# A change to a kernel

A Trainium2 kernel in raw Bass. Each change is traced through the code before it is run; then its result is given, and at the end why.

## The inputs

From the reference program:

~~~python
D_MODEL = 1024
BATCH = 1
SEQ = 256
DEPTH = 2
N_MIXERS = 2
N_RET_LAYERS = (DEPTH + 1) // 2
N_CONV_LAYERS = DEPTH // 2
RET_HEADS = D_MODEL // 256
RET_QK_DIM = D_MODEL // RET_HEADS
RET_V_DIM = 2 * D_MODEL // RET_HEADS
RET_CHUNK = 128
ROPE_BASE = 10000.0
CONV_WIDTH = 31
FF_DIM = 7 * D_MODEL // 2
N_EXPERTS = 8
TOP_K = 2
EPS = 1e-6
kernel_name = "hybrid_retention_conformer_moe"
_drawn_inputs = setup_inputs
def setup_inputs(seed: int = 0) -> dict:
    key = jax.random.key(seed)
    ks = jax.random.split(key, 20)
    f32 = jnp.float32
    D, F, E = D_MODEL, FF_DIM, N_EXPERTS
    ret_in = 2 * RET_HEADS * RET_QK_DIM + 2 * RET_HEADS * RET_V_DIM
    ret_v = RET_HEADS * RET_V_DIM
    def nrm(k, shape, fan_in):
        return jax.random.normal(k, shape, f32) * (fan_in ** -0.5)
    def gain(k, shape):
        return 1.0 + 0.02 * jax.random.normal(k, shape, f32)
    def bias(k, shape):
        return 0.02 * jax.random.normal(k, shape, f32)
    return {
        "x": jax.random.normal(ks[0], (BATCH, SEQ, D), f32),
        "positions": jnp.broadcast_to(jnp.arange(SEQ, dtype=jnp.int32)[None, :], (BATCH, SEQ)),
        "norm_mix_g": gain(ks[1], (DEPTH, D)),
        "norm_ffn_g": gain(ks[2], (DEPTH, D)),
        "final_norm_g": gain(ks[3], (D,)),
        "ret_w_in": nrm(ks[4], (N_RET_LAYERS, D, ret_in), D),
        "ret_w_out": nrm(ks[5], (N_RET_LAYERS, ret_v, D), ret_v),
        "conv_w_pw1": nrm(ks[6], (N_CONV_LAYERS, D, 2 * D), D),
        "conv_b_pw1": bias(ks[7], (N_CONV_LAYERS, 2 * D)),
        "conv_w_dw": nrm(ks[8], (N_CONV_LAYERS, CONV_WIDTH, D), CONV_WIDTH),
        "conv_b_dw": bias(ks[9], (N_CONV_LAYERS, D)),
        "conv_ln_g": gain(ks[10], (N_CONV_LAYERS, D)),
        "conv_ln_b": bias(ks[11], (N_CONV_LAYERS, D)),
        "conv_w_pw2": nrm(ks[12], (N_CONV_LAYERS, D, D), D),
        "conv_b_pw2": bias(ks[13], (N_CONV_LAYERS, D)),
        "ffn_w_gu": nrm(ks[14], (N_RET_LAYERS, D, 2 * F), D),
        "ffn_w_down": nrm(ks[15], (N_RET_LAYERS, F, D), F),
        "moe_w_router": nrm(ks[16], (N_CONV_LAYERS, D, E), D),
        "moe_w_gu": nrm(ks[17], (N_CONV_LAYERS, E, D, 2 * F), D),
        "moe_w_down": nrm(ks[18], (N_CONV_LAYERS, E, F, D), F),
    }
def setup_inputs(seed=0):
    import zlib
    import numpy as np
    out = dict(_drawn_inputs(seed))
    spreads = {}
    factors = {'final_norm_g': 9.07,
     'conv_b_pw1': 3.942,
     'conv_ln_g': 2.844,
     'conv_ln_b': 6.661,
     'conv_b_pw2': 4.827}
    for name, (base, spread) in spreads.items():
        noise = np.random.default_rng([zlib.crc32(name.encode()), seed]).standard_normal(out[name].shape)
        drawn = base * np.exp(spread * noise) if base else spread * noise
        out[name] = __import__('jax').numpy.asarray(drawn.astype(out[name].dtype))
    for name, factor in factors.items():
        out[name] = (out[name] * factor).astype(out[name].dtype)
    return out
~~~

## The kernel

This version passes the check below. Parts that the changes do not touch are left out, as marked.

~~~python
import numpy as np
import concourse.bass as bass
from concourse import mybir
from contextlib import ExitStack
SEQ, D, P = 256, 1024, 128
TILES = SEQ // P
HEADS, DQK, DV = 4, 256, 512
FF, NE = 3584, 8
TAPS = 31
EPS = 1e-6
BANK = 512
DC = D // P
RAW, SPLIT = 6, 3
# ... lines 14 to 20 left out
B_MOE = B_PW2 + 4
# ... lines 22 to 26 left out
HALF = P // 2
# ... lines 28 to 37 left out
def trunk(nc, x, positions, norm_mix_g, norm_ffn_g, final_norm_g, ret_w_in, ret_w_out, conv_w_pw1,
# ... lines 39 to 41 left out
    ALU, ACT, AX = mybir.AluOpType, mybir.ActivationFunctionType, mybir.AxisListType
    ctx = ExitStack()
    with ctx:
        ctx.enter_context(nc.allow_non_contiguous_dma(reason="small vectors"))
        cursor = [(nc.sbuf_base + 63) // 64 * 64]
        def at(name, shape, dt, where=None):
            size = int(np.prod(shape[1:])) * 4
            off = cursor[0] if where is None else where
            if where is None:
                cursor[0] += (size + 63) // 64 * 64
            assert off + size <= nc.sbuf_usable_end, (name, off + size)
            return nc.alloc_sbuf_tensor_at(name, shape, dt, offset=off)
# ... lines 54 to 56 left out
        res = at("res", [P, TILES, D], f32)
# ... lines 58 to 65 left out
        ident, earlier, ones, iota, fold, share = (mats[:, i, :] for i in range(6))
# ... lines 67 to 73 left out
        rstd = at("rstd", [P, 2], f32)
# ... lines 75 to 92 left out
        S = at("S", [P, 2, 384], f32, r_at + 8192)
# ... lines 94 to 126 left out
        hT32 = at("hT32", [P, DC, SEQ], f32, conv_at + 16384)
        m_at = conv_at + 24576
        yh = at("yh", [P, 2, D], f32r, m_at)
        yl = at("yl", [P, 2, D], f32r, m_at + 8192)
        spare = [at("spare0", [P, BLK], f32, m_at), at("spare1", [P, BLK], f32, conv_at + 8192),
                 at("spare2", [P, BLK], f32, m_at + 8192), at("spare3", [P, BLK], f32, conv_at + 16384)]
        ring = raw + spare
        onehot = at("onehot", [P, TILES, 2 * P], f32r, m_at + 16384)
        onehotT = at("onehotT", [P, 2, SEQ], f32r, m_at + 18432)
        identr = at("identr", [P, P], f32r, m_at + 20480)
        wr = at("wr", [P, DC, NE], f32, m_at + 20992)
        route = at("route", [P, NE * NE + 2 * NE], f32, m_at + 26048)
        perm = at("perm", [P, NE, NE], f32, m_at + 20992)
# ... lines 140 to 146 stand in the diff
        comb = at("comb", [P, TILES, NE + 1], f32, m_at + 23232)
        plan = at("plan", [P, 3, NE + 1], i32, m_at + 23360)
        planf = at("planf", [P, 6, NE], f32, m_at + 23488)
        slot = at("slot", [P, NE, 2 * TILES, 2], f32, m_at + 23680)
        zeros = at("zeros", [P, BANK], f32r, m_at + 24000)
        z_rows = nc.dram_tensor("z_rows", (SEQ + 1, D), f32, kind="Internal").ap()
        table = nc.dram_tensor("slot_table", (2 * NE * P, 1), f32, kind="Internal").ap()
        by_slot = table.rearrange("(p n) o -> p (n o)", p=P)
        xg = at("xg", [P, 4, D], f32, conv_at)
        fill = at("fill", [P, 2 * NE], f32, m_at + 21248)
        token = at("token", [P, 3], f32, m_at + 21312)
        row_of = at("row_of", [P, NE, 2], i32, m_at + 21376)
        mark = at("mark", [P, TILES, NE], f32, m_at + 21632)
        twice = at("twice", [P, NE], f32, m_at + 21696)
        both = at("both", [P, TILES], f32, m_at + 21760)
        cell = at("cell", [P, 2, TILES], f32, m_at + 21824)
        second = at("second", [P, 2, TILES], f32, m_at + 21888)
        address = at("address", [P, 2, TILES], i32, m_at + 21952)
        doubled = at("doubled", [P, NE, 2], f32, m_at + 22016)
        low = at("low", [P, NE, 2], f32, m_at + 22080)
        folded = at("folded", [P, NE, 2], f32, m_at + 22144)
# ... lines 168 to 176 left out
        X = [xx[:, :, 0, :], xx[:, :, 1, :], xb0, xb1]
        bank = [ctx.enter_context(nc.psum_tensor(f"bank{i}", [P, BANK], f32)) for i in range(8)]
        def sem(name):
            return ctx.enter_context(nc.semaphore(name))
# ... lines 181 to 186 left out
        L = {n: sem(f"ld_{n}") for n in ("x0", "x1", "pos", "gain0", "gain1", "gain2", "gain3", "gain4", "mats", "ident",
# ... lines 188 to 190 left out
        rstd_done = sem("rstd_done")
# ... lines 192 to 195 left out
        zT_done = sem("zT_done")
# ... lines 197 to 215 left out
        res_done = sem("res_done")
# ... lines 217 to 247 left out
        hT32_done = sem("hT32_done")
        hT32b_done = sem("hT32b_done")
        lg_ps = sem("lg_ps")
        lg_max = sem("lg_max")
        ex_done = sem("ex_done")
        sel_done = sem("sel_done")
        rank_ps = sem("rank_ps")
        plan_done = sem("plan_done")
        moe_set = sem("moe_set")
# ... lines 257 to 260 left out
        onehot_done = sem("onehot_done")
# ... lines 262 to 275 left out
        rows2_in = sem("rows2_in")
        side_rows_in = sem("side_rows_in")
        gate1_out = sem("gate1_out")
# ... lines 279 to 286 stand in the diff
        order_done = sem("order_done")
        sorted_done = sem("sorted_done")
        side_onehot_done = sem("side_onehot_done")
# ... lines 290 to 307 left out
        dve_seq = sem("dve_seq")
# ... lines 309 to 313 left out
        DOWN = [[bank[4], bank[5]], [bank[6], bank[7]]]
# ... lines 315 to 321 left out
        SCAT_LAST = [bank[0], bank[2], bank[4], bank[5]]
# ... lines 323 to 334 left out
        def landings(block, six=0):
# ... lines 336 to 339 left out
            count = block // RAW + 1 + split_in_two
# ... lines 341 to 366 left out
        def _(sp):
            for t in range(TILES):
                sp.dma_start(res[:, t, :], x[0, t * P:(t + 1) * P, :]).then_inc(L[f"x{t}"], 16)
            def load(base, src, six=0):
# ... lines 371 to 373 left out
                if before >= 0:
                    sp.wait_ge(lo_done, before + 1 + 6 * six)
                elif place == RAW:
                    sp.wait_ge(lnb_ps, 1)
# ... lines 378 to 384 stand in the diff
                return w[half * 512:(half + 1) * 512, bass.ds(col, BANK)].rearrange("(c p) n -> p c n", p=P)
            def rows(w, row):
                return w[bass.ds(row, 256), :].rearrange("(c p) n -> p c n", p=P)
            for n in range(12):
                for half in range(2):
                    load(2 * n + half, cols(ret_w_in[0], half, n * BANK))
                if n == 0:
                    sp.dma_start(posi[:, :], positions[0].rearrange("(t p) -> p t", p=P)).then_inc(L["pos"], 16)
                    sp.dma_start(freq[:, :], c_freq.partition_broadcast(P)).then_inc(L["freq"], 16)
                    for i, w in enumerate((conv_b_dw, conv_ln_g, conv_ln_b)):
                        sp.dma_start(small[i * DC:(i + 1) * DC, :], w[0].rearrange("(c p) -> c p", p=P)).then_inc(L["small"], 16)
                    sp.dma_start(small[3 * DC:5 * DC, :], conv_b_pw1[0].rearrange("(c p) -> c p", p=P)).then_inc(L["small"], 16)
                    sp.dma_start(small[5 * DC:6 * DC, :], norm_ffn_g[1].rearrange("(c p) -> c p", p=P)).then_inc(L["small"], 16)
# ... lines 398 to 414 left out
            for b in range(8):
                q, half = b // 2, b % 2
                sp.wait_ge(lo_done, B_PW1 + b - RAW + 1)
# ... lines 418 to 478 left out
            for t in range(TILES):
                for h in range(2):
                    sp.wait_ge(z_done, 16 + 2 * t + h + 1)
                    cols = slice(h * BANK, (h + 1) * BANK)
                    sp.dma_start(out[0, t * P:(t + 1) * P, cols], z[:, t, cols]).then_inc(out_done, 16)
            sp.wait_ge(out_done, 64)
        @block.gpsimd
        def _(pool):
# ... lines 487 to 490 left out
            def root(k):
                for t in range(TILES):
                    pool.wait_ge(ms_done, 2 * k + t + 1)
                    nc.gpsimd.tensor_tensor(rstd[:, t:t + 1], ms[:, t:t + 1], mhalf[:, 0:1], ALU.pow).then_inc(rstd_done, 1)
# ... lines 495 to 503 left out
            for g in range(GROUPS):
                nc.gpsimd.memset(phases[g][:, 0:PAD // 2], 0.0).then_inc(pad_set, 1)
# ... lines 506 to 512 stand in the diff
            nc.gpsimd.memset(tot[:, 2:3], 0.0).then_inc(scat_ps, 2)
            nc.gpsimd.memset(plan[:, 0:2, 0:1], 0).then_inc(moe_set, 1)
# ... lines 515 to 517 left out
            def build_onehot(dst, place):
                for h in range(2):
                    for n in range(2 * TILES):
                        at_ = n % 2 * P + h * HALF
# ... lines 522 to 524 left out
            seq = [0]
            def own(ins):
                seq[0] += 1
                ins.then_inc(pool_seq, 1)
                pool.wait_ge(pool_seq, seq[0])
# ... lines 530 to 535 left out
            for k in range(2):
                for t in range(TILES):
                    nc.gpsimd.indirect_dma_start(out=table, out_offset=bass.IndirectOffsetOnAxis(ap=address[:, k, t:t + 1], axis=0),
                                                 in_=token[:, t:t + 1], in_offset=None).then_inc(table_done, 16)
# ... lines 540 to 557 left out
            def later_plan():
# ... lines 559 to 565 left out
                nc.gpsimd.tensor_copy(plan[:, 0, 2:NE + 1], planf[:, 0, 1:NE]).then_inc(order_done, 1)
# ... lines 567 to 571 left out
            for h in range(2):
                nc.gpsimd.dma_start(flat[1][h * HALF:(h + 1) * HALF, :], by_slot[0:HALF, :]).then_inc(table_read, 16)
# ... lines 574 to 583 left out
            for place in range(1, SIDE):
# ... lines 585 to 594 left out
                build_onehot(onehot, place).then_inc(onehot_done, 1)
# ... lines 596 to 602 left out
        def _(act):
            seq = [0]
            def own(ins):
                seq[0] += 1
                ins.then_inc(act_seq, 1)
                act.wait_ge(act_seq, seq[0])
            act.dma_start(mats[:, 0, :], c_mats[:, 0, :]).then_inc(L["ident"], 16)
            act.dma_start(gains[0:1, 0, :], norm_mix_g[0:1, :]).then_inc(L["gain0"], 16)
            act.dma_start(mats[:, 1:6, :], c_mats[:, 1:6, :]).then_inc(L["mats"], 16)
            def squares(k, tiles=range(TILES)):
                for t in tiles:
                    if k == 0:
# ... lines 615 to 621 stand in the diff
                base, six = absolute(base, six)
                place = home(base, six)
                act.wait_ge(landed_in[place], 16 * landings(base, six) + 16 * six)
                if base >= SPLIT:
                    act.wait_ge(whi_read, base - SPLIT + 1 + 6 * six)
                    act.wait_ge(lo_done, base - SPLIT + 1 + 6 * six)
                nc.scalar.activation(whi[base % SPLIT][:, :], ring[place][:, :], ACT.Copy).then_inc(hi_done, 1)
            def xh_evac(k, tiles=range(TILES)):
                for t in tiles:
                    for q in range(2):
                        act.wait_ge(zT_done, 4 * k + 2 * t + q + 1)
                        nc.scalar.activation(xh[:, 4 * q:4 * q + 4, t, :],
                                             bank[2 * t + q][:, :].rearrange("p (c n) -> p c n", c=4),
                                             ACT.Copy).then_inc(xh_done, 1)
# ... lines 636 to 650 left out
            for n in range(1, 12):
                hi(2 * n)
                hi(2 * n + 1)
                if n == 1:
                    act.wait_ge(small_ps, 1)
                    nc.scalar.activation(smallT[:, :], bank[4][:, 256:304], ACT.Copy).then_inc(small_sb, 1)
                    nc.scalar.activation(wdwT[:, :], bank[4][:, 0:248], ACT.Copy).then_inc(small_sb, 1)
# ... lines 658 to 665 left out
            for h in range(HEADS):
                act.wait_ge(qkT_done, 2 * h + 1)
                nc.scalar.activation(qT[:, 2 * h:2 * h + 2, :], bank[QKT[2 * h]][:, :].rearrange("p (c n) -> p c n", c=2),
                                     ACT.Copy).then_inc(qTc, 1)
# ... lines 670 to 675 left out
            def oTh_evac(h):
                for t in range(TILES):
                    act.wait_ge(oT_ps, 2 * h + t + 1)
                    nc.scalar.activation(oTh[:, 4 * h:4 * h + 4, t * P:(t + 1) * P],
                                         bank[6 + t][:, :].rearrange("p (c n) -> p c n", c=4), ACT.Copy).then_inc(oTh_done, 1)
# ... lines 681 to 825 left out
            for t in range(TILES):
                act.wait_ge(lnr_done, 1)
                nc.scalar.activation(diag[:, t, :], ident, ACT.Copy, scale=lnv[:, 1, t:t + 1]).then_inc(lnd_done, 1)
            for c in range(DC):
                act.wait_ge(yn_done, c + 1)
                own(nc.scalar.activation(y[:, c, :], y[:, c, :], ACT.Silu, bias=smallT[:, 2 * DC + c:2 * DC + c + 1],
                                         scale=smallT[:, DC + c:DC + c + 1]))
                nc.scalar.activation(xh[:, c, :, :], y[:, c, :].rearrange("p (t n) -> p t n", t=TILES), ACT.Copy).then_inc(vh_done, 1)
# ... lines 834 to 854 stand in the diff
            nc.scalar.activation(warm[:, 0:1], smallT[:, 0:1], ACT.Silu)
            act.wait_ge(zn_done, 2)
            for t in range(TILES):
                act.dma_start(z_rows[t * P:(t + 1) * P, :], z[:, t, :]).then_inc(z_stored, 16)
            def xh_gathered(e, banks=bank):
                for q in range(2):
                    act.wait_ge(gather_ps, 2 * e + q + 1)
                    nc.scalar.activation(xh[:, 4 * q:4 * q + 4, 0, :], banks[q][:, :].rearrange("p (c n) -> p c n", c=4),
                                         ACT.Copy).then_inc(xeh_done, 1)
# ... lines 864 to 869 left out
            def ohT_evac(e, tiles):
                act.wait_ge(ohT_ps, e + 1)
                nc.scalar.activation(onehotT[:, 0:tiles, :],
                                     bank[6][:, 0:tiles * SEQ].rearrange("p (s n) -> p s n", s=tiles),
                                     ACT.Copy).then_inc(ohT_done, 1)
            def y_hi(used):
                act.wait_ge(pe_done, used)
                for n in range(2):
                    nc.scalar.activation(yh[:, 0, n * BANK:(n + 1) * BANK], DOWN[0][n][:, :], ACT.Copy).then_inc(yh_done, 1)
# ... lines 879 to 988 left out
            def turned(s, kind):
                if kind == FEW:
# ... lines 991 to 993 left out
                    nc.scalar.activation(up_sum, halves_of(bank[2])[0], ACT.Copy).then_inc(hid_done, 1)
# ... lines 995 to 1035 left out
            def side_y_hi():
                act.wait_ge(side_done, 1)
                act.wait_ge(tile1_free, 2 * MAINS)
                for n in range(2):
                    nc.scalar.activation(yh[:, 0, n * BANK:(n + 1) * BANK], SIDE_DOWN[0][n][:, :], ACT.Copy).then_inc(yh_done, 1)
                nc.scalar.activation(yh[:, 1, :], acc[:, :], ACT.Copy).then_inc(side_yh_done, 1)
# ... lines 1042 to 1048 left out
                    plain_step(s + 4 + j, kind, six + j)
                hidden_hi(s + STEPS, kind)
            def main_onehotT_out(i):
# ... lines 1052 to 1057 stand in the diff
                if part == 0:
                    few_front(e)
                for i in steps_of(part):
# ... lines 1061 to 1158 left out
        def _(dve):
            seq = [0]
            def own(ins):
                seq[0] += 1
                ins.then_inc(dve_seq, 1)
                dve.wait_ge(dve_seq, seq[0])
# ... lines 1165 to 1174 left out
            def normalise(k, t, halves=(0, 1)):
                dve.wait_ge(L[f"gain{k}"], 16)
                dve.wait_ge(rstd_done, 2 * k + t + 1)
                for h in halves:
                    cols = slice(h * BANK, (h + 1) * BANK)
# ... lines 1180 to 1195 left out
            def normalise_first(t):
                dve.wait_ge(gain_ps, 1)
                dve.wait_ge(rstd_done, t + 1)
                for h in range(2):
                    cols = slice(h * BANK, (h + 1) * BANK)
# ... lines 1201 to 1268 left out
            def head(h):
# ... lines 1270 to 1278 left out
                for t in range(TILES):
                    m = 2 * h + t
                    nc.vector.scalar_tensor_tensor(o[:, h, t, :], bank[OB[h] + t][:, :], mv[:, m, 0:1], sg[:, h, t, :],
                                                   ALU.subtract, ALU.mult).then_inc(o_free, 1)
            def oTl_evac(h):
                for t in range(TILES):
                    dve.wait_ge(oTh_done, 2 * h + t + 1)
                    nc.vector.tensor_tensor(oTl[:, 4 * h:4 * h + 4, t * P:(t + 1) * P],
                                            bank[6 + t][:, :].rearrange("p (c n) -> p c n", c=4),
                                            oTh[:, 4 * h:4 * h + 4, t * P:(t + 1) * P].bitcast(f32),
                                            ALU.subtract).then_inc(oTl_done, 1)
# ... lines 1290 to 1308 left out
            def residual(n, used, banks=DOWN):
                for t in range(TILES):
# ... lines 1311 to 1314 left out
                    for h in range(2):
                        cols = slice(h * BANK, (h + 1) * BANK)
                        last = nc.vector.tensor_tensor(res[:, t, cols], banks[t][h][:, :], res[:, t, cols], ALU.add)
                    last.then_inc(res_done, 1)
# ... lines 1319 to 1323 left out
            def add_banks(t, banks):
                for h in range(2):
                    cols = slice(h * BANK, (h + 1) * BANK)
                    last = nc.vector.tensor_tensor(res[:, t, cols], banks[t][h][:, :], res[:, t, cols], ALU.add)
# ... lines 1328 to 1334 stand in the diff
            lo(B_FFN)
            dve.wait_ge(half_down, 1)
            add_banks(0, DOWN_R)
            times_gain(1, 0)
            dve.wait_ge(pe_done, B_FFN)
            add_banks(1, DOWN_R)
            times_gain(1, 1)
# ... lines 1342 to 1371 left out
            def vl(c):
                dve.wait_ge(vh_done, c + 1)
                nc.vector.tensor_tensor(xl[:, c, :, :], y[:, c, :].rearrange("p (t n) -> p t n", t=TILES),
                                        xh[:, c, :, :].bitcast(f32), ALU.subtract).then_inc(vl_done, 1)
# ... lines 1376 to 1433 left out
            count = [0]
# ... lines 1435 to 1481 left out
            dve.wait_ge(L["wr"], 16)
# ... lines 1483 to 1485 left out
            for c in range(DC):
                nc.vector.tensor_tensor(y[:, c, :], y[:, c, :], bank[0][:, 0:SEQ], ALU.subtract).then_inc(yc_done, 1)
# ... lines 1488 to 1502 left out
            for t in range(TILES):
                last = nc.vector.tensor_tensor(res[:, t, :], res[:, t, :], bias2[:, :], ALU.add)
# ... lines 1505 to 1578 stand in the diff
                for q in range(2):
                    dve.wait_ge(xeh_done, 2 * e + q + 1)
# ... lines 1581 to 1586 stand in the diff
            more = w64[:, 0, 0, :].rearrange("p (a b) -> p a b", a=NE)
            tied = w64[:, 0, 1, :].rearrange("p (a b) -> p a b", a=NE)
            nc.vector.tensor_tensor(more, of_f, of_e, ALU.is_gt)
            own(nc.vector.tensor_tensor(tied, of_f, of_e, ALU.is_equal))
            own(nc.vector.tensor_tensor(tied, tied, before, ALU.mult))
            own(nc.vector.tensor_tensor(more, more, tied, ALU.add))
            own(nc.vector.reduce_sum(planf[:, 5, :], more, AX.X))
            own(nc.vector.tensor_tensor(perm[:, :, :], planf[:, 5, :].unsqueeze(1).to_broadcast([P, NE, NE]),
# ... lines 1595 to 1618 left out
            def y_lo(e):
                for n in range(2):
                    dve.wait_ge(yh_done, 2 * e + n + 1)
                    cols = slice(n * BANK, (n + 1) * BANK)
                    nc.vector.tensor_tensor(yl[:, 0, cols], DOWN[0][n][:, :], yh[:, 0, cols].bitcast(f32),
                                            ALU.subtract).then_inc(yl_done, 1)
            def y_lo2(n2):
                dve.wait_ge(y2h_done, n2 + 1)
                for n in range(2):
                    cols = slice(n * BANK, (n + 1) * BANK)
                    last = nc.vector.tensor_tensor(yl[:, 1, cols], DOWN[1][n][:, :], yh[:, 1, cols].bitcast(f32), ALU.subtract)
                last.then_inc(y2l_done, 1)
            def accumulate(e, banks=SCAT, share_at=None, halves=(0, 1)):
                for n in halves:
                    dve.wait_ge(scat_ps, 2 * e + n + 1)
                    for t in range(TILES):
                        cols = slice(n * BANK, (n + 1) * BANK)
# ... lines 1636 to 1639 left out
                        if n == 1:
                            last.then_inc(res_done, 1)
# ... lines 1642 to 1742 left out
            def side_sum(n):
                dve.wait_ge(acc_set, 1)
                dve.wait_ge(tile1_done, n)
                for h in range(2):
                    cols = slice(h * BANK, (h + 1) * BANK)
# ... lines 1748 to 1794 left out
            def side_y_lo():
                for n in range(2):
                    dve.wait_ge(yh_done, 2 * SIDE + n + 1)
                    cols = slice(n * BANK, (n + 1) * BANK)
                    nc.vector.tensor_tensor(yl[:, 0, cols], SIDE_DOWN[0][n][:, :], yh[:, 0, cols].bitcast(f32),
                                            ALU.subtract).then_inc(yl_done, 1)
                dve.wait_ge(side_yh_done, 1)
                nc.vector.tensor_tensor(yl[:, 1, :], acc[:, :], yh[:, 1, :].bitcast(f32), ALU.subtract).then_inc(side_yl_done, 1)
# ... lines 1803 to 1809 left out
                plain_step(s + 5, kind, six + 1)
                plain_step(s + 6, kind, six + 2, True)
            def row_addresses():
# ... lines 1813 to 1820 stand in the diff
                own(nc.vector.scalar_tensor_tensor(mark[:, :, :], ranks, 2.0 * NE, mark[:, :, :], ALU.mult, ALU.add))
                nc.vector.reduce_max(cell[:, 0, :], mark[:, :, :], AX.X)
                own(nc.vector.reduce_sum(both[:, :], mark[:, :, :], AX.X))
                own(nc.vector.tensor_tensor(cell[:, 1, :], both[:, :], cell[:, 0, :], ALU.subtract))
                own(nc.vector.tensor_scalar(second[:, :, :], cell[:, :, :], 2.0 * NE * (P + 1) + 0.5, 1.0 - 2.0 * NE * P,
                                            ALU.is_gt, ALU.mult))
                for t in range(TILES):
                    nc.vector.tensor_scalar(token[:, t:t + 1], token[:, 2:3], -1.0, P * (t + 1) - 1.0, ALU.mult, ALU.add)
# ... lines 1829 to 1931 left out
            for n in range(2):
                dve.wait_ge(yh_done, 2 * NE + n + 1)
                cols = slice(n * BANK, (n + 1) * BANK)
# ... lines 1935 to 1938 left out
            for t in range(TILES):
                dve.wait_ge(scat_ps, 2 * NE + t + 1)
                for n in range(2):
                    cols = slice(n * BANK, (n + 1) * BANK)
# ... lines 1943 to 1947 left out
        def _(pe):
# ... lines 1949 to 2312 left out
            for r in range(4):
# ... lines 2314 to 2326 left out
                for t in range(TILES):
                    for c in range(2):
                        for n in range(2):
                            last = nc.tensor.matmul(DOWN[t][n][:, :], xh[:, 2 * r + c, t, :],
                                                    wlo[base % SPLIT][:, c * D + n * BANK:c * D + (n + 1) * BANK],
                                                    start=False, stop=r == 3 and c == 1)
                    if r == 3 and t == 0:
# ... lines 2334 to 2368 stand in the diff
                    for t in range(TILES):
                        last = nc.tensor.matmul(dst, z[:, t, c * P:(c + 1) * P],
                                                onehot[:, t, tile * P:(tile + 1) * P].bitcast(f32),
# ... lines 2372 to 2382 left out
            def side_gather():
                pe.wait_ge(side_rows_in, 32)
                for c in range(DC):
                    for t in range(TILES):
                        at_ = c % 2 * SEQ + t * P
# ... lines 2388 to 2395 left out
            def scatter(e, tiles, banks=SCAT, back=onehotT, halves=(0, 1)):
                for n in halves:
                    cols = slice(n * BANK, (n + 1) * BANK)
# ... lines 2399 to 2429 left out
            def expert(e, need):
                six, done = STEPS * e, STEPS * e + STEPS
                pe.wait_ge(onehot_done, e + 1)
# ... lines 2433 to 2448 left out
                pe.wait_ge(res_done, 2 * e + 8)
# ... lines 2450 to 2479 left out
            pe.wait_ge(zn_done, TILES)
            pe.wait_ge(onehot0_done, 1)
# ... lines 2482 to 2488 stand in the diff
                expert(e, need)
            def plain_turn(dst, src):
                for c in range(4):
                    last = nc.tensor.transpose(dst[:, c * P:(c + 1) * P], src[:, c * P:(c + 1) * P], ident)
# ... lines 2493 to 2666 left out
            for t in range(TILES):
                for n in range(2):
                    dst, cols = SCAT_LAST[2 * t + n][:, :], slice(n * BANK, (n + 1) * BANK)
# ... lines 2670 to 2673 left out
def constants():
# ... lines 2675 to 2685 left out
    lg = np.log1p(-(2.0 ** (-5.0 - np.arange(HEADS, dtype=np.float64))))
# ... lines 2687 to 2695 left out
    route = np.concatenate([(e[None, :] < e[:, None]).reshape(-1), first, rank_at]).astype(f)
# ... lines 2697 to 2713 left out
~~~

## The check

Each version is built for the chip and then run in the instruction-level simulator with its race detector on. The run must end, and the outputs must be finite and agree with the reference within bounds. A version can fail by a data race, a semaphore race, a deadlock, NaN or inf, wrong values, a read of memory that it has not written, or a refusal by the build. The simulator fills memory that was never written with NaN and refuses most reads of bytes that still belong to an earlier tile.

## Change 1, to the kernel above

~~~diff
--- before.py
+++ after.py
@@ -140,7 +140,6 @@
         sorted4 = at("sorted4", [P, 4, NE], f32, m_at + 21504)
         lg = at("lg", [P, TILES, NE], f32, m_at + 21504)
         srt = at("srt", [P, TILES, 8], f32, m_at + 21568)
-        lgT = at("lgT", [NE, SEQ], f32, m_at + 21632)
         w64 = at("w64", [P, 2, TILES, 64], f32, m_at + 21632)
         rk = at("rk", [P, 8, TILES, NE], f32, m_at + 22656)
         tot = at("tot", [P, 4], f32, m_at + 23168)
@@ -279,8 +278,8 @@
         gate1_ps = sem("gate1_ps")
         onehot0_done = sem("onehot0_done")
         wr_done = sem("wr_done")
-        lgT_ps = sem("lgT_ps")
-        lgT_done = sem("lgT_done")
+        res_half = sem("res_half")
+        lg_sb = sem("lg_sb")
         tile1_done = sem("tile1_done")
         acc_set = sem("acc_set")
         side_done = sem("side_done")
@@ -378,7 +377,7 @@
                 elif place == RAW + 2:
                     sp.wait_ge(lo_done, B_MOE + 1)
                 elif place == RAW + 3:
-                    sp.wait_ge(lgT_ps, TILES)
+                    sp.wait_ge(lg_ps, TILES)
                 dst = ring[place][:, :].rearrange("p (c n) -> p c n", c=src.shape[1])
                 sp.dma_start(dst, src).then_inc(landed_in[place], 16)
             def cols(w, half, col):
@@ -506,7 +505,6 @@
             nc.gpsimd.memset(zeros[:, :].bitcast(f32), 0.0).then_inc(moe_set, 1)
             nc.gpsimd.memset(onehotT[:, :, :].bitcast(f32), 0.0).then_inc(moe_set, 1)
             nc.gpsimd.memset(comb[:, :, 0:1], 0.0).then_inc(moe_set, 1)
-            nc.gpsimd.memset(rk[:, 5, 0, :], 0.0).then_inc(moe_set, 1)
             nc.gpsimd.memset(fill[:, :], float(SEQ)).then_inc(fill_set, 1)
             nc.gpsimd.memset(tot[:, 0:1], 0.0).then_inc(yh_done, 2)
             nc.gpsimd.memset(tot[:, 1:2], 0.0).then_inc(yl_done, 2)
@@ -615,7 +613,10 @@
                         act.wait_ge(L[f"x{t}"], 16)
                         act.wait_ge(mhalf_set, 2)
                     else:
-                        act.wait_ge(res_done, 2 * (k - 1 if k < 4 else k - 1 + NE) + t + 1)
+                        if k == 3:
+                            act.wait_ge(res_half, 2 * t + 2)
+                        else:
+                            act.wait_ge(res_done, 2 * (k - 1 if k < 4 else k - 1 + NE) + t + 1)
                     dst = unread[:, t, :] if k == 1 else unread3[:, t, :] if k == 3 else z[:, t, :]
                     nc.scalar.activation(dst, res[:, t, :], ACT.Square, accum_out=ss[:, t:t + 1]).then_inc(ss_done, 1)
             def hi(base, six=0):
@@ -834,21 +835,18 @@
             hi(B_PW2 + 3)
             hi(B_MOE)
             hi(B_MOE + 1)
-            for t in range(TILES):
-                if t == 0:
-                    squares(3, (0,))
-                act.wait_ge(zT_done, 12 + 2 * t + 1)
-                nc.scalar.activation(hT32[:, 0:4, t * P:(t + 1) * P],
-                                     bank[2 * t][:, :].rearrange("p (c n) -> p c n", c=4), ACT.Copy).then_inc(hT32_done, 1)
-            squares(3, (1,))
-            for t in range(TILES):
-                act.wait_ge(lgT_ps, t + 1)
-                nc.scalar.activation(lgT[:, t * P:(t + 1) * P], bank[4 + t][0:NE, 0:P], ACT.Copy).then_inc(lgT_done, 1)
+            def hT32_evac(t, q):
+                act.wait_ge(zT_done, 12 + 2 * t + q + 1)
+                nc.scalar.activation(hT32[:, 4 * q:4 * q + 4, t * P:(t + 1) * P],
+                                     bank[2 * t + q][:, :].rearrange("p (c n) -> p c n", c=4), ACT.Copy).then_inc(hT32_done, 1)
+            hT32_evac(0, 0)
+            hT32_evac(0, 1)
+            hT32_evac(1, 1)
+            squares(3)
             for t in range(TILES):
                 act.wait_ge(z_done, 12 + 2 * t + 2)
                 act.wait_ge(rstd_done, 6 + t + 1)
                 nc.scalar.activation(z[:, t, :], z[:, t, :], ACT.Copy, scale=rstd[:, t:t + 1]).then_inc(zn_done, 1)
-            hi(B_MOE + 2)
             nc.scalar.activation(identr[:, :], ident, ACT.Copy).then_inc(identr_done, 1)
             act.wait_ge(lg_max, 1)
             nc.scalar.activation(rk[:, 0, :, :], rk[:, 7, :, :], ACT.Exp).then_inc(ex_done, 1)
@@ -1052,6 +1050,7 @@
                 act.wait_ge(ohT_ps, i + SOLO + 1)
                 nc.scalar.activation(onehotT[:, 0, :], bank[3][:, 0:SEQ], ACT.Copy).then_inc(ohT_done, 1)
             xh_gathered(0)
+            hi(B_MOE + 2)
             act.wait_ge(plan_done, 1)
             hi(B_MOE + 3)
             def part_few(e, part):
@@ -1328,7 +1327,10 @@
                 last.then_inc(res_done, 1)
             def times_gain(k, t):
                 dve.wait_ge(L[f"gain{k}"], 16)
-                dve.wait_ge(res_done, 2 * k - 1 + t)
+                if k == 3:
+                    dve.wait_ge(res_half, 2 * t + 2)
+                else:
+                    dve.wait_ge(res_done, 2 * k - 1 + t)
                 for h in range(2):
                     cols = slice(h * BANK, (h + 1) * BANK)
                     nc.vector.tensor_tensor(z[:, t, cols], res[:, t, cols], gains[:, k % 2, cols], ALU.mult).then_inc(z_done, 1)
@@ -1505,74 +1507,74 @@
             own(last)
             lo(B_MOE)
             lo(B_MOE + 1)
+            def add_halves(t):
+                for h in range(2):
+                    cols = slice(h * BANK, (h + 1) * BANK)
+                    last = nc.vector.tensor_tensor(res[:, t, cols], DOWN[t][h][:, :], res[:, t, cols], ALU.add)
+                    last.then_inc(res_half, 1)
             dve.wait_ge(half_down, 3)
-            add_banks(0, DOWN)
+            add_halves(0)
             dve.wait_ge(pe_done, B_MOE)
-            add_banks(1, DOWN)
+            add_halves(1)
+            dve.wait_ge(zT_done, 15)
+            nc.vector.tensor_copy(hT32[:, 0:4, P:SEQ],
+                                  bank[2][:, :].rearrange("p (c n) -> p c n", c=4)).then_inc(hT32b_done, 1)
+            times_gain(3, 0)
             mean_square(3, 0)
-            for t in range(TILES):
-                dve.wait_ge(zT_done, 12 + 2 * t + 2)
-                nc.vector.tensor_copy(hT32[:, 4:8, t * P:(t + 1) * P],
-                                      bank[2 * t + 1][:, :].rearrange("p (c n) -> p c n", c=4)).then_inc(hT32b_done, 1)
-            times_gain(3, 0)
+            times_gain(3, 1)
             mean_square(3, 1)
-            times_gain(3, 1)
+            nc.vector.tensor_scalar(twice[:, :], iota[:, 0:NE], 2.0, 1.0, ALU.mult, ALU.add)
+            nc.vector.reduce_sum(token[:, 2:3], earlier, AX.X)
             dve.wait_ge(L["route"], 16)
-            dve.wait_ge(lg_ps, 1)
-            for t in range(TILES):
-                dve.wait_ge(rstd_done, 6 + t + 1)
-                last = nc.vector.tensor_scalar(lg[:, t, :], bank[6][:, t * NE:(t + 1) * NE], rstd[:, t:t + 1], None, ALU.mult)
-            own(last)
+            dve.wait_ge(lg_ps, TILES)
+            own(nc.vector.tensor_copy(lg[:, :, :], bank[6][:, 0:TILES * NE].rearrange("p (t e) -> p t e", t=TILES)))
             before = route[:, 0:64].rearrange("p (a b) -> p a b", a=NE)
-            for t in range(TILES):
-                le = lg[:, t, :].unsqueeze(2).to_broadcast([P, NE, NE])
-                lf = lg[:, t, :].unsqueeze(1).to_broadcast([P, NE, NE])
-                nc.vector.tensor_tensor(w64[:, 0, t, :].rearrange("p (a b) -> p a b", a=NE), lf, le, ALU.is_gt)
-                last = nc.vector.tensor_tensor(w64[:, 1, t, :].rearrange("p (a b) -> p a b", a=NE), lf, le, ALU.is_equal)
-            own(last)
-            own(nc.vector.tensor_tensor(w64[:, 1, :, :], w64[:, 1, :, :],
+            pairs = [w64[:, i, :, :].rearrange("p t (a b) -> p t a b", a=NE) for i in range(2)]
+            own(nc.vector.tensor_tensor(pairs[0], lg[:, :, :].unsqueeze(2).to_broadcast([P, TILES, NE, NE]),
+                                        lg[:, :, :].unsqueeze(3).to_broadcast([P, TILES, NE, NE]), ALU.is_ge))
+            own(nc.vector.tensor_tensor(w64[:, 1, :, :], w64[:, 0, :, :],
                                         route[:, 0:64].unsqueeze(1).to_broadcast([P, TILES, 64]), ALU.mult))
-            own(nc.vector.tensor_tensor(w64[:, 0, :, :], w64[:, 0, :, :], w64[:, 1, :, :], ALU.add))
-            own(nc.vector.reduce_sum(rk[:, 1, :, :], w64[:, 0, :, :].rearrange("p t (a b) -> p t a b", a=NE), AX.X))
-            own(nc.vector.tensor_scalar(rk[:, 4, :, :], rk[:, 1, :, :], 1.5, None, ALU.is_lt))
-            nc.vector.tensor_copy(rk[:, 6, 0, :], rk[:, 4, 0, :])
-            nc.vector.tensor_tensor(rk[:, 6, 1, :], rk[:, 4, 0, :], rk[:, 4, 1, :], ALU.add).then_inc(sel_done, 1)
+            own(nc.vector.tensor_tensor(pairs[0], pairs[1], pairs[1].rearrange("p t a b -> p t b a"), ALU.subtract))
+            own(nc.vector.reduce_sum(rk[:, 1, :, :], pairs[0], AX.X))
+            nc.vector.scalar_tensor_tensor(rk[:, 4, :, :], rk[:, 1, :, :], NE - 2.5,
+                                           iota[:, 0:NE].unsqueeze(1).to_broadcast([P, TILES, NE]),
+                                           ALU.add, ALU.is_lt).then_inc(sel_done, 1)
             for t in range(TILES):
                 own(nc.vector.max(srt[:, t, :], lg[:, t, :]))
-                last = nc.vector.tensor_scalar(rk[:, 7, t, :], lg[:, t, :], srt[:, t, 0:1], None, ALU.subtract)
+                dve.wait_ge(rstd_done, 6 + t + 1)
+                last = nc.vector.tensor_scalar(rk[:, 7, t, :], lg[:, t, :], srt[:, t, 0:1], rstd[:, t:t + 1],
+                                               ALU.subtract, ALU.mult)
             last.then_inc(lg_max, 1)
             dve.wait_ge(rank_ps, 1)
+            dve.wait_ge(sel_done, 1)
             pref = bank[5][:, 0:TILES * NE].rearrange("p (t e) -> p t e", t=TILES)
             own(nc.vector.scalar_tensor_tensor(rk[:, 5, :, :], pref, 1.0, rk[:, 4, :, :], ALU.add, ALU.mult))
+            def first_rows(tile, h, places, base):
+                for t in range(TILES):
+                    at_ = tile * P + h * HALF
+                    last = nc.vector.tensor_scalar(onehot[:, t, at_:at_ + HALF], iota[:, base:base + HALF],
+                                                   places[:, t:t + 1], None, ALU.is_equal)
+                return last
+            first_place = rk[:, 5, :, 0]
+            folded_place = slot[:, 0, 0:2 * TILES:2, 1]
+            dve.wait_ge(rank_ps, 2)
+            nc.vector.tensor_scalar(planf[:, 3, 0:1], bank[5][:, 2 * NE:2 * NE + 1], HALF + 0.5, -float(HALF), ALU.is_gt,
+                                    ALU.mult).then_inc(dve_seq, 1)
+            seq[0] += 1
+            first_rows(0, 0, first_place, 1)
+            dve.wait_ge(dve_seq, seq[0])
+            own(nc.vector.tensor_scalar(folded_place, first_place, planf[:, 3, 0:1], None, ALU.add))
+            first_rows(0, 1, folded_place, 1).then_inc(onehot0_done, 1)
+            dve.wait_ge(moe_set, 4)
             for i in range(3):
-                last = nc.vector.tensor_scalar(planf[:, i, :], bank[5][:, 2 * NE:3 * NE], (i + 1) * HALF + 0.5, None, ALU.is_gt)
+                last = nc.vector.tensor_scalar(planf[:, i, 0:1], bank[5][:, 2 * NE:2 * NE + 1], (i + 1) * HALF + 0.5, None,
+                                               ALU.is_gt)
             own(last)
-            nc.vector.tensor_scalar(planf[:, 3, :], planf[:, 0, :], -float(HALF), HALF - 1.0, ALU.mult,
-                                    ALU.add).then_inc(res_done, 2)
-            last = nc.vector.tensor_tensor(planf[:, 4, :], planf[:, 1, :], planf[:, 2, :], ALU.subtract)
-            own(last)
-            own(nc.vector.tensor_scalar(planf[:, 4, :], planf[:, 4, :], float(HALF), -1.0 - P, ALU.mult, ALU.add))
-            dve.wait_ge(moe_set, 5)
-            for t in range(TILES):
-                place = rk[:, 5, t, :]
-                nc.vector.tensor_scalar(slot[:, 0:NE, 2 * t, 0], place, -1.0, None, ALU.add)
-                nc.vector.tensor_tensor(slot[:, 0:NE, 2 * t, 1], place, planf[:, 3, :], ALU.add)
-                nc.vector.tensor_scalar(slot[:, 0:NE, 2 * t + 1, 0], place, -1.0 - P, None, ALU.add)
-                last = nc.vector.tensor_tensor(slot[:, 0:NE, 2 * t + 1, 1], place, planf[:, 4, :], ALU.add)
-            own(last)
-            def first_onehot(tile):
-                for h in range(2):
-                    for t in range(TILES):
-                        at_ = tile * P + h * HALF
-                        last = nc.vector.tensor_scalar(onehot[:, t, at_:at_ + HALF], iota[:, h * HALF:(h + 1) * HALF],
-                                                       slot[:, 0, 2 * t + tile, h:h + 1], None, ALU.is_equal)
-                return last
-            first_onehot(0).then_inc(onehot0_done, 1)
-            first_onehot(1).then_inc(onehot_done, 1)
             count = bank[5][:, 2 * NE:3 * NE]
             nc.vector.tensor_copy(rk[:, 6, 0, :], count)
-            nc.vector.tensor_copy(rk[:, 6, 1, :], iota[:, 0:NE])
-            own(nc.vector.tensor_tensor(planf[:, 5, :], count, route[:, 64:64 + NE], ALU.add))
+            nc.vector.tensor_copy(rk[:, 6, 1, :], iota[:, 0:NE]).then_inc(res_done, 4)
+            own(nc.vector.tensor_tensor(planf[:, 4, 0:1], planf[:, 1, 0:1], planf[:, 2, 0:1], ALU.subtract))
+            nc.vector.tensor_tensor(planf[:, 5, :], count, route[:, 64:64 + NE], ALU.add)
             own(nc.vector.tensor_tensor(planf[:, 0, 0:1], planf[:, 0, 0:1], planf[:, 1, 0:1], ALU.add))
             nc.vector.tensor_tensor(plan[:, 0, 1:2], planf[:, 0, 0:1], planf[:, 2, 0:1], ALU.add).then_inc(plan_done, 1)
             def xl_gathered(e, banks=bank):
@@ -1581,6 +1583,12 @@
                     nc.vector.tensor_tensor(xl[:, 4 * q:4 * q + 4, 0, :], banks[q][:, :].rearrange("p (c n) -> p c n", c=4),
                                                    xh[:, 4 * q:4 * q + 4, 0, :].bitcast(f32), ALU.subtract).then_inc(xel_done, 1)
             xl_gathered(0)
+            second_place = slot[:, 0, 1:2 * TILES:2, :]
+            own(nc.vector.tensor_scalar(planf[:, 4, 0:1], planf[:, 4, 0:1], float(HALF), -1.0 - P, ALU.mult, ALU.add))
+            nc.vector.tensor_scalar(second_place[:, :, 0], first_place, -1.0 - P, None, ALU.add)
+            own(nc.vector.tensor_scalar(second_place[:, :, 1], first_place, planf[:, 4, 0:1], None, ALU.add))
+            first_rows(1, 0, second_place[:, :, 0], 0)
+            first_rows(1, 1, second_place[:, :, 1], HALF).then_inc(onehot_done, 1)
             lo(B_MOE + 2)
             of_e = planf[:, 5, :].unsqueeze(2).to_broadcast([P, NE, NE])
             of_f = planf[:, 5, :].unsqueeze(1).to_broadcast([P, NE, NE])
@@ -1813,8 +1821,6 @@
                 ranks = sorted4[:, 0:TILES, :]
                 nc.vector.tensor_scalar(doubled[:, :, 0], sorted4[:, 2, :], HALF + 0.5, None, ALU.is_lt)
                 nc.vector.tensor_scalar(doubled[:, :, 1], sorted4[:, 2, :], P + HALF + 0.5, None, ALU.is_lt)
-                nc.vector.tensor_scalar(twice[:, :], iota[:, 0:NE], 2.0, 1.0, ALU.mult, ALU.add)
-                nc.vector.reduce_sum(token[:, 2:3], earlier, AX.X)
                 own(nc.vector.tensor_scalar(mark[:, :, :], ranks, 0.5, None, ALU.is_gt))
                 own(nc.vector.tensor_tensor(mark[:, :, :], mark[:, :, :],
                                             twice[:, :].unsqueeze(1).to_broadcast([P, TILES, NE]), ALU.mult))
@@ -2334,35 +2340,39 @@
                         last.then_inc(half_down, 1)
                 last.then_inc(pe_done, 1)
             for t in range(TILES):
-                pe.wait_ge(res_done, 5 + t)
                 for c in range(DC):
+                    if c % 4 == 0:
+                        pe.wait_ge(res_half, 2 * t + c // 4 + 1)
                     last = nc.tensor.transpose(bank[2 * t + c // 4][:, c % 4 * P:(c % 4 + 1) * P],
                                                res[:, t, c * P:(c + 1) * P], ident)
                     if c % 4 == 3:
                         last.then_inc(zT_done, 1)
             pe.wait_ge(wr_done, 1)
             for t in range(TILES):
-                pe.wait_ge(hT32_done, t + 1)
-                pe.wait_ge(hT32b_done, t + 1)
                 for c in range(DC):
-                    last = nc.tensor.matmul(bank[4 + t][0:NE, 0:P], wr[:, c, :], hT32[:, c, t * P:(t + 1) * P],
+                    if c % 4 == 0:
+                        if t == 0:
+                            pe.wait_ge(hT32_done, c // 4 + 1)
+                        elif c == 0:
+                            pe.wait_ge(hT32b_done, 1)
+                        else:
+                            pe.wait_ge(hT32_done, 3)
+                    last = nc.tensor.matmul(bank[6][:, t * NE:(t + 1) * NE], hT32[:, c, t * P:(t + 1) * P], wr[:, c, :],
                                             start=c == 0, stop=c == DC - 1)
-                last.then_inc(lgT_ps, 1)
-            for t in range(TILES):
-                pe.wait_ge(lgT_done, t + 1)
-                last = nc.tensor.transpose(bank[6][:, t * NE:(t + 1) * NE], lgT[:, t * P:(t + 1) * P], ident[0:NE, 0:NE])
-            last.then_inc(lg_ps, 1)
+                last.then_inc(lg_ps, 1)
             def keep_busy(products):
                 for _ in range(products):
                     nc.tensor.matmul(bank[7][:, :], zeros[:, 0:P], zeros[:, :], start=True, stop=True)
-            pe.wait_ge(moe_set, 5)
+            pe.wait_ge(moe_set, 4)
             keep_busy(6)
             pe.wait_ge(sel_done, 1)
-            nc.tensor.matmul(bank[5][:, 0:3 * NE], earlier,
-                             rk[:, 4:6, :, :].rearrange("p i t e -> p (i t e)")[:, 0:3 * NE], start=True, stop=False)
-            nc.tensor.matmul(bank[5][:, NE:3 * NE], ones, rk[:, 6, :, :].rearrange("p t e -> p (t e)"),
-                             start=False, stop=True).then_inc(rank_ps, 1)
-            keep_busy(4)
+            nc.tensor.matmul(bank[5][:, 0:2 * NE], earlier, rk[:, 4, :, :].rearrange("p t e -> p (t e)"),
+                             start=True, stop=False)
+            nc.tensor.matmul(bank[5][:, NE:2 * NE], ones, rk[:, 4, 0, :], start=False, stop=True).then_inc(rank_ps, 1)
+            for t in range(TILES):
+                last = nc.tensor.matmul(bank[5][:, 2 * NE:3 * NE], ones, rk[:, 4, t, :], start=t == 0, stop=t == TILES - 1)
+            last.then_inc(rank_ps, 1)
+            keep_busy(3)
             def gather(tile, halfway=None):
                 for c in range(DC):
                     dst = bank[2 * tile + c // 4][:, c % 4 * P:(c % 4 + 1) * P]
@@ -2482,7 +2492,7 @@
             gather(0, gather_ps).then_inc(gather_ps, 1)
             pe.wait_ge(identr_done, 1)
             pe.wait_ge(plan_done, 1)
-            pe.wait_ge(moe_set, 5)
+            pe.wait_ge(moe_set, 4)
             with pe.Fori(0, SOLO) as e:
                 need = need_of(pe, e)
                 opening_gates(e, need)
~~~

### Trace

1. The hunks in order.
- The `lgT` buffer (m_at+21632) goes. `w64`, `srt` and `lg` keep their places.
- Semaphores `lgT_ps` and `lgT_done` go. `res_half` and `lg_sb` come.
- The load into ring place 9 (`spare3`, over `hT32`) now waits for `lg_ps` 2.
- The memset of `rk[:, 5, 0, :]` goes, so `moe_set` ends at 4 on the waits.
- `squares(3)` and `times_gain(3)` wait on `res_half`.
- ACT evacuates banks 0, 1, 3 into `hT32` and DVE evacuates bank 2. `hi(B_MOE + 2)` moves after `xh_gathered(0)`.
- DVE: `add_halves`, the early writes of `twice` and `token[:, 2:3]`, new rank arithmetic, and `first_rows` for `onehot`.
- `xl_gathered(0)` now precedes the second one-hot tile.
- `row_addresses` loses its writes of `twice` and `token[:, 2:3]`.
- PE: half waits, router products straight into bank 6, rank and count products in bank 5, and `keep_busy(3)`.

2. Residual halves. `add_halves(0)` gives `res_half` 1 and 2, and `add_halves(1)` gives 3 and 4. PE at t=0 waits 1 and 2, and at t=1 waits 3 and 4. ACT and `times_gain` wait 2 or 4. All increments come from DVE in order. `add_halves(1)` reads banks 6 and 7, and PE writes bank 6 only after `res_half` 4. The router product therefore has bank 6 to itself.

3. Evacuation. `zT_done` is 13, 14, 15, 16 for banks 0, 1, 2, 3. `hT32_evac(0,0)` waits 13, `(0,1)` waits 14, and `(1,1)` waits 12+2+1+1=16. DVE waits 15 for bank 2. PE at t=0 waits `hT32_done` 1 and 2. At t=1 it waits `hT32b_done` 1 and `hT32_done` 3. Each chunk has its writer.

4. Could the new order lock? ACT's squares need `res_half` 4, given by DVE before its `zT_done` 15 wait. PE reaches 15 at `res_half` 3. DVE's `mean_square(3, 0)` follows ACT's squares, which need only PE's 16 and DVE's `add_halves`. The moved `hi(B_MOE + 2)` sits after `gather_ps`. `gather_ps` needs `onehot0_done` and `zn_done`, and DVE reaches `onehot0_done` before `lo(B_MOE + 2)`. No cycle appears in the printed lines.

5. `lg` now holds unscaled logits. The scale is positive, so the order is the same, and `rk[:, 7]` multiplies the difference by `rstd`. The matmul output is [128 tokens, 8], which matches `bank[6][:, t * NE:(t + 1) * NE]`.

6. Rank arithmetic. `pairs[0][a,b]` is lg_b >= lg_a. The mask `route[:, 0:64]` is b < a. Subtracting the transpose and summing gives S = #(b<a, lg_b>=lg_a) − #(b>a, lg_a>=lg_b). The true rank is S + 7 − a. Rank < 1.5 means S + 5.5 < a, and `NE - 2.5` is 5.5 against `iota`. For a=0 as largest, S=−7 and −1.5 < 0 selects it. For a=7 as largest, S=0 and 5.5 < 7 selects it. The selection is right.

7. One-hot places. The old comparison for half 0 was place−1 against `iota[j]`. The new one is place against `iota[j+1]`. The old half 1 was place+63−64·big against 64+j, and the new is place−64·big against 1+j. These agree, and an unselected place of 0 still matches nothing. The second tile uses the old formulas after `planf[:, 4, 0:1]`.

8. Bank 5. `start=True` writes columns 0:16, then `start=False` adds onto 8:16, then `rank_ps` is 1. The count group starts again with `start=True` on columns 16:24. That clears bits and not data, so the finished prefixes survive, as the Trainium skill on PSUM states. But DVE after `dve.wait_ge(rank_ps, 1)` reads `bank[5][:, 0:TILES * NE]` while PE may write columns 16:24. The columns are disjoint, yet the bank and quadrants are the same, and the skill's PSUM page calls that pair a collision when the accesses coincide. Only `rank_ps` 2 would order them, and that wait comes after the read. This stays open as a schedule-dependent hazard.

9. `res_done`. The two dropped increments of `add_banks` and the former +2 are replaced by `.then_inc(res_done, 4)`, so the total of 8 needed by `pe.wait_ge(res_done, 2 * e + 8)` at e=0 is kept. `lg_sb` has no printed user. The `moe_set` waits drop by one with the one memset removed.

10. Same-engine reads. `rk[:, 4]` is covered by `sel_done`, and `planf[:, 3, 0:1]` by the hand-made `dve_seq` step, whose `seq[0] += 1` matches its increment. `planf` 0 to 2 are followed by `own(last)`.

11. The moved writes: do they survive until their reads? `token` lies at m_at+21312 to 21324. `fill` ends at 21312, `row_of` starts at 21376, `wr` ends at 20992+256=21248, and `lg` starts at 21504. `token[:, 2:3]` overlaps none of these.

12. `twice` is [P, 8] f32 at m_at+21696 to 21728. `w64` is [P, 2, 2, 64] f32 at m_at+21632, 1024 bytes, up to 22656. `twice` therefore lies inside `w64[:, 0, 0, :]`, at its elements 16 to 23, the row a=2 of the pair table.

13. Order on DVE: `nc.vector.tensor_scalar(twice[:, :], iota..., 2.0, 1.0, ...)` runs first, then `own(nc.vector.tensor_tensor(pairs[0], ...))` writes all of `w64[:, 0]`. Later `more = w64[:, 0, 0, :]` writes the same bytes again with comparisons. The removed line in `row_addresses` was the write that came after these. The whole opening of that function is printed, and no other write of `twice` remains before `own(nc.vector.tensor_tensor(mark, mark, twice..., ALU.mult))`.

14. Consequence. Instead of 1, 3, ..., 15, `twice` holds whatever `w64` was last given there. `mark` is then such a leftover value or 0, plus 16 times the rank. `cell` and `address` lose the expert number, so token numbers land in the wrong cells of `slot_table`. Different experts' tokens share cells, while other cells keep the fill value 256, the extra row of `z_rows`. The later experts gather wrong or missing rows. The bytes are written and finite, so nothing here makes NaN.

15. Weighing. The loss of `twice` happens on every schedule and damages the routed rows of the table-driven experts. The simulator could instead refuse that read if it tracks ownership between overlapping fixed-offset tensors. The bank 5 overlap is met earlier in time but concerns disjoint columns and depends on coincidence. The forecast is finite outputs with wrong values from the clobbered `twice`.

Verdict before the run: it gives wrong values (chance of passing: 4 in 100).

### Result

The version failed with a data race.

~~~text
PsumBankConflict: PSUM bank conflict (core 0): DVE READ(bank5) and the earlier PE WRITE(bank5) both use PSUM bank 5, partitions 0-31, and nothing orders them: the earlier instruction is PE instruction #2653 and engine DVE is only synchronized with PE instructions through #2651.
Prior Instruction I-9779 :  PE Matmult out=[dt.float32@bank5_set+16:[[512, 128], [1, 8]]] in=[dt.float32@rk_136_set+72:[[128, 128], [1, 8]], dt.float32@mats_65_set+256:[[768, 128], [1, 128]]] start_tensor_calc=False stop_tensor_calc=True tile_size=(128, 128) tile_position=(0, 0)  update:S[rank_ps]++1
Current Instruction I-5378 : DVE TensorScalarPtr wait:S[sel_done]>=1 out=[dt.float32@rk_136_set+80:[[128, 128], [1, 16]]] in=[dt.float32@bank5_set:[[512, 128], [1, 16]], 1, dt.float32@rk_136_set+64:[[128, 128], [1, 16]]] op0=AluOpType.add reverse0=False op1=AluOpType.mult reverse1=False apply_transpose=False is_tensor_scalar_addr=False is_scalar_tensor_tensor=True is_tensor_tensor_scan=False negate_second_output=False  update:S[dve_seq]++1
~~~

## Trying a fix

Step 8 found it: the DVE read of `bank5` columns 0:16 counts PE only through #2651, while #2653 writes the counts at 16. The read has to wait for `rank_ps` 2. The `twice` overwrite of steps 12 to 14 is mended too.

~~~diff
--- before.py
+++ after.py
@@ -1524,5 +1524,4 @@
             times_gain(3, 1)
             mean_square(3, 1)
-            nc.vector.tensor_scalar(twice[:, :], iota[:, 0:NE], 2.0, 1.0, ALU.mult, ALU.add)
             nc.vector.reduce_sum(token[:, 2:3], earlier, AX.X)
             dve.wait_ge(L["route"], 16)
@@ -1546,5 +1545,5 @@
                                                ALU.subtract, ALU.mult)
             last.then_inc(lg_max, 1)
-            dve.wait_ge(rank_ps, 1)
+            dve.wait_ge(rank_ps, 2)
             dve.wait_ge(sel_done, 1)
             pref = bank[5][:, 0:TILES * NE].rearrange("p (t e) -> p t e", t=TILES)
@@ -1558,5 +1557,4 @@
             first_place = rk[:, 5, :, 0]
             folded_place = slot[:, 0, 0:2 * TILES:2, 1]
-            dve.wait_ge(rank_ps, 2)
             nc.vector.tensor_scalar(planf[:, 3, 0:1], bank[5][:, 2 * NE:2 * NE + 1], HALF + 0.5, -float(HALF), ALU.is_gt,
                                     ALU.mult).then_inc(dve_seq, 1)
@@ -1822,4 +1820,5 @@
                 nc.vector.tensor_scalar(doubled[:, :, 0], sorted4[:, 2, :], HALF + 0.5, None, ALU.is_lt)
                 nc.vector.tensor_scalar(doubled[:, :, 1], sorted4[:, 2, :], P + HALF + 0.5, None, ALU.is_lt)
+                nc.vector.tensor_scalar(twice[:, :], iota[:, 0:NE], 2.0, 1.0, ALU.mult, ALU.add)
                 own(nc.vector.tensor_scalar(mark[:, :, :], ranks, 0.5, None, ALU.is_gt))
                 own(nc.vector.tensor_tensor(mark[:, :, :], mark[:, :, :],
~~~

With `rank_ps` 2 every product into `bank5` is complete before DVE reads it. PE needs only `sel_done` to get there, so no deadlock arises, and `keep_busy(3)` uses bank 7. `twice` is again written after the last printed use of `w64`, while `token[:, 2:3]` stays early in bytes of its own. The remaining risk is a left-out line that shares the `token` bytes or relies on the dropped `slot` and `planf` values. Chance of passing: 82 in 100.

The patched version passed the check.

The passing run confirms that the `bank5` conflict is gone and that no deadlock followed. The patch cures it, giving up DVE's early prefix read. The forecast's "PE needs only `sel_done`" is too narrow: `moe_set` 4 and the router waits come first. The place of the `row_addresses` call and the `token` bytes rest on left-out lines. The run does not show that `twice` alone would have failed, and settles nothing about a chip.

## Why change 1 failed

The Trainium skill's PSUM page decides the case: ordering between two engines is owed per bank and 32-partition quadrant, so disjoint columns do not help. Before the change one `rank_ps` increment followed both matmuls into bank 5, and the `keep_busy(4)` behind them wrote bank 7.

A chip is exposed too. Where the accesses coincide, that page reports `PSUM_COLLISION`, status 1004 and mostly wrong data for the reader. Whether they would was not run.

The trace in hindsight. Step 8 found the pair, the bank and the missing wait, then left it as "a schedule-dependent hazard". Step 15 ranked it below the `twice` fault because it "concerns disjoint columns and depends on coincidence". The check needs no overlap in time: its message says "nothing orders them". The printed order settled the ranking: `rank_ps` 1, the `pref` read, then the wait for 2. The read also comes long before `row_addresses` uses `twice`.

Steps 11 to 13 recount correctly: `twice` at m_at+21696 is elements 16 to 23 of `w64`, and the later write was removed. The patched version puts that write back into `row_addresses` and drops the early one. What step 14 says of `address` and the later experts rests on left-out lines. The effect of the `twice` fault was never run by itself, since the first check stopped before it and the patch mended both. The selection arithmetic in step 6 and the `res_done` total in step 9 hold.

To carry over. When one semaphore step over a PSUM bank is split in two so that a reader can start early, check that no later matmul behind the first step writes the same bank and quadrant unordered with that reader, whatever its columns. Rank such an unordered pair by where it stands in the program, not by how likely the overlap seems.
